# A transformer layer: mixer, top-4 routing, and 32 gated experts

A Trainium2 kernel in Tile, and a series of changes to it. Each change is traced through the code, then its result is given.

The kernel normalises and mixes 256 tokens, then routes each token to four of 32 experts. One-hot matmuls gather each expert's tokens into `xg`, up to 96 per expert, and `counts` holds how many each expert received. The expert loop runs on TensorE, ScalarE and VectorE inside `tc.If` blocks that pick a 32-row or a 64-row form plus a 32-row overflow, while the sync queue streams weights into rotating pieces. Results are added to `acc` for experts 0 to 30. For the last expert they accumulate in the PSUM banks `fin`, after `rare` has handled any expert with more than 96 tokens; slots and dependencies tracked per tile order all of this.

## The inputs

The reference program's inputs, by name, type and shape:

~~~text
x: float32 [1, 256, 1024]
c: float32 [1, 1024]
w_mod: float32 [1, 1024, 6144]
b_mod: float32 [1, 6144]
norm_pre_mix: float32 [1, 1024]
norm_post_mix: float32 [1, 1024]
w_in: float32 [1, 1024, 5632]
da_lambda_q1: float32 [1, 64]
da_lambda_k1: float32 [1, 64]
da_lambda_q2: float32 [1, 64]
da_lambda_k2: float32 [1, 64]
da_subln: float32 [1, 128]
hg_lb_logits: float32 [2, 512]
hg_norm: float32 [1, 128]
w_branch_a: float32 [1, 512, 1024]
w_branch_b: float32 [1, 512, 1024]
w_out: float32 [1, 1024, 1024]
norm_pre_ffn: float32 [1, 1024]
norm_post_ffn: float32 [1, 1024]
router_w: float32 [1, 1024, 32]
router_b: float32 [1, 32]
w_gate_up: float32 [1, 32, 1024, 2048]
b_gate_up: float32 [1, 32, 2048]
w_down: float32 [1, 32, 1024, 1024]
b_down: float32 [1, 32, 1024]
~~~

## The kernel

This version passes the check below. Parts that the changes do not touch are left out, as marked.

~~~python
import math
from collections import deque
from contextlib import ExitStack, nullcontext
import numpy as np
import concourse.bass as bass
import concourse.tile as tile
from concourse import mybir
from concourse.masks import make_identity
from concourse._compat import with_exitstack
F32 = mybir.dt.float32
F32R = mybir.dt.float32r
BF16 = mybir.dt.bfloat16
I32 = mybir.dt.int32
AF = mybir.ActivationFunctionType
ALU = mybir.AluOpType
AX = mybir.AxisListType
ET = mybir.EngineType
PSUM = bass.MemoryType.PSUM
P = 128
D = 1024
S = 256
KD = D // P
NT = S // P
NE = 32
TOPK = 4
DFF = 1024
H = 4
EPS = 1e-6
LIMIT = 7.0
ALPHA = 1.702
LAMBDA_INIT = 0.8 - 0.6 * math.exp(0.0)
CH = 64
C = 64
CA = 96
U = 32
EB = 2
BIG = 3.0e38
NA = 16
NM = 2
LASTS = 27
NEG = float(np.finfo(np.float32).min)
@with_exitstack
def kernel_body(ctx, tc, a, out):
    nc = tc.nc
    const = ctx.enter_context(tc.tile_pool(name="const", bufs=1, side="left"))
    arena = ctx.enter_context(tc.tile_pool(name="arena", bufs=1, side="left"))
    small = ctx.enter_context(tc.tile_pool(name="small", bufs=4, side="left"))
    lctx = ExitStack()
    late = lctx.enter_context(tc.tile_pool(name="late", bufs=1, side="right"))
    psa = ctx.enter_context(tc.tile_pool(name="psa", bufs=4, space=PSUM))
    psb = ctx.enter_context(tc.tile_pool(name="psb", bufs=2, space=PSUM))
    psc = ctx.enter_context(tc.tile_pool(name="psc", bufs=2, space=PSUM))
    def bank(pool, *shape):
        t = pool.tile([P, 512], F32, name="bank")
        if not shape:
            return t
        if len(shape) == 2:
            return t[:, : shape[0] * shape[1]].rearrange("p (a b) -> p a b", b=shape[1])
        return t[:, : shape[0]]
    piece = lambda i, dt=F32: (arena if i < NA else mo).tile([P, 2048], dt, name="piece", tag=f"ar{i}", bufs=1)
    held = {}
    def ar(i):
        if i not in held:
            held[i] = piece(i)
        return held[i]
    slots = deque()
    def use(*pieces):
        slots.clear()
        slots.extend(pieces)
    def chunk(src, *shape):
        v = part(spot(), 0, *shape)
        nc.sync.dma_start(v, src)
        return v
    def spot():
        slots.rotate(-1)
        return piece(slots[-1])
    def part(t, off, *shape):
        t = ar(t) if isinstance(t, int) else t
        v = t[:, off : off + int(np.prod(shape))]
        if len(shape) == 2:
            return v.rearrange("p (a b) -> p a b", b=shape[1])
        if len(shape) == 3:
            return v.rearrange("p (a b c) -> p a b c", b=shape[1], c=shape[2])
        return v
    ordered = {}
    def seq(engine, f):
        with tc.issue_after(ordered[engine].ins) if engine in ordered else nullcontext():
            ordered[engine] = f()
    V, A, T, G_ = "vector", "scalar", "tensor", "gpsimd"
    now = lambda engine, f: f()
    parts = deque((11, 12, 13))
    def split(v, n, m, order=False):
        hi = late.tile([P, 2048], F32R, name="hi", bufs=3).rearrange("p (a b) -> p a b", b=m)
        (seq if order else now)(A, lambda: nc.scalar.copy(hi, v))
        lo = piece(parts[0], F32R).rearrange("p (a b) -> p a b", b=m)
        parts.rotate(-1)
        (seq if order else now)(V, lambda: nc.vector.tensor_tensor(lo, v, hi.bitcast(F32), ALU.subtract))
        return hi, lo
    def split_between(v, m, before):
        hi = late.tile([P, 2048], F32R, name="hi", bufs=3).rearrange("p (a b) -> p a b", b=m)
        lo = piece(parts[0], F32R).rearrange("p (a b) -> p a b", b=m)
        parts.rotate(-1)
        for i in range(2):
            before(i)
            h = slice(2 * i, 2 * i + 2)
            seq(A, lambda: nc.scalar.copy(hi[:, h], v[:, h]))
            seq(V, lambda: nc.vector.tensor_tensor(lo[:, h], v[:, h], hi[:, h].bitcast(F32), ALU.subtract))
        return hi, lo
    def mm3(out, lhs, rhs, start, stop):
        (ah, al), (bh, bl) = lhs, rhs
        nc.tensor.matmul(out, ah, bh, start=start, stop=False, skip_group_check=True)
        nc.tensor.matmul(out, ah, bl, start=False, stop=False, skip_group_check=True)
        return nc.tensor.matmul(out, al, bh, start=False, stop=stop, skip_group_check=True)
    rows = lambda ap, r0, n: ap[r0 : r0 + n * P, :].rearrange("(k p) n -> p k n", p=P)
    as_rows = lambda ap: ap.rearrange("(r q) -> r q", q=P)
    one_row = lambda ap: ap.rearrange("(o q) -> o q", o=1)
    x = const.tile([P, NT, D], F32, name="x")
    nc.sync.dma_start(x, a["x"].rearrange("(t p) d -> p t d", p=P))
    crow = late.tile([KD, P], F32, name="crow")
    nc.sync.dma_start(crow, as_rows(a["c"]))
    vec = late.tile([P, P], F32, name="vec")
# ... lines 122 to 124 left out
    def mod_loads(h, between=()):
        ws, between = [], list(between)
        for i in range(KD // 2):
            w = part(piece(slots.popleft()), 0, 2, 2, 512)
            for m in range(2):
                nc.sync.dma_start(w[:, m], rows(a["w_mod"], 2 * P * i, 2)[:, :, 512 * (2 * m + h) : 512 * (2 * m + h + 1)])
                for r0, r1, n in between[:2]:
                    nc.sync.dma_start(vec[r0:r1], as_rows(a[n]))
                del between[:2]
            ws.append(w)
        return ws
    use(1, 4, 5, 6)
    mods = mod_loads(0, vec_rows)
    ident = const.tile([P, P], F32, name="ident")
    make_identity(nc, ident)
    mhalf = const.tile([P, 8], F32, name="mhalf")
    nc.gpsimd.memset(mhalf, -0.5)
    ones = late.tile([P, P], F32, name="ones")
    nc.gpsimd.memset(ones, 1.0)
    lower = late.tile([P, P], F32, name="lower")
    nc.gpsimd.affine_select(out=lower, in_=ones, pattern=[[1, P]], compare_op=ALU.is_gt, fill=0.0,
                            base=0, channel_multiplier=-1)
    iota = const.tile([P, S + CA], F32, name="iota")
    nc.gpsimd.iota(iota, pattern=[[1, S + CA]], base=1, channel_multiplier=0, allow_small_or_imprecise_dtypes=True)
    xn2 = const.tile([P, NT, D], F32, name="xn2")
    acc = const.tile([P, NT, D], F32, name="acc")
    gw2 = const.tile([P, KD], F32, name="gw2")
    s2 = late.tile([P, D], F32, name="s2")
    bgu = const.tile([96, 2 * DFF], BF16, name="bgu")
    sel = const.tile([96, NE], BF16, name="sel")
    cols = late.tile([P, P], F32, name="cols")
    modc = const.tile([P, 32], F32, name="modc")
    sa1 = late.tile([P, KD], F32, name="sa1")
    sa2 = const.tile([P, KD], F32, name="sa2")
    posm = const.tile([P, NT, NE], F32, name="posm")
    gates = const.tile([P, NT, NE], F32, name="gates")
    counts = const.tile([1, NE + 1], I32, name="counts")
    homes = {"s0": (0, 0), "s1": (0, 1024), "s3": (1, 0), "s7": (1, 1024), "s4": (7, 0), "s8": (7, 1024),
             "s2": (s2, 0), "sx0": (xn2[:, 0], 0), "sx1": (xn2[:, 1], 0), "s5": (acc[:, 0], 0), "s6": (acc[:, 1], 0)}
    home = lambda n, *shape: part(*homes[n], *shape)
    t4 = lambda n: home(n, H, S)
    turn = {}
    def rot(n, *shape):
        t, off, size, bufs = {"t0": (4, 0, 512, 2), "t1": (4, 1024, 512, 2), "t2": (5, 0, 512, 2), "at": (5, 1024, 256, 2)}[n]
        turn[n] = (turn.get(n, -1) + 1) % bufs
        return part(t, off + size * turn[n], *shape)
    def rstd_of(ss, n, dim):
        v = small.tile([P, 8], F32, name="rs_v")[:, :n]
        r = small.tile([P, 8], F32, name="rs_r")[:, :n]
        nc.vector.tensor_scalar(v, ss, 1.0 / dim, EPS, ALU.mult, ALU.add)
        nc.gpsimd.tensor_tensor(r, v, mhalf[:, :n], ALU.pow)
        return r
    def square_mean(junk, v, ms):
        return nc.scalar.activation(junk, v, AF.Square, scale=D**-0.5, accum_out=ms)
    def rstd_of_halves(ms, order=False):
        v = small.tile([P, 1], F32, name="rh_v")
        r = small.tile([P, 1], F32, name="rh_r")
        (seq if order else now)(V, lambda: nc.vector.scalar_tensor_tensor(v, ms[:, 0:1], EPS, ms[:, 1:2], ALU.add, ALU.add))
        nc.gpsimd.tensor_tensor(r, v, mhalf[:, 0:1], ALU.pow)
        return r
    pt = bank(psb, KD)
    nc.tensor.transpose(pt, crow, ident[0:KD, 0:KD])
    csil = late.tile([P, KD], F32, name="csil")
    first = nc.scalar.activation(csil, pt, AF.Sigmoid)
    nc.vector.tensor_tensor(csil, pt, csil, ALU.mult)
    csx = late.tile([P, KD, 32], F32, name="csx")
    nc.vector.tensor_copy(csx, csil.unsqueeze(2).to_broadcast([P, KD, 32]))
    ssx = late.tile([P, NT], F32, name="ssx")
    with tc.issue_after(first.ins):
        for t in range(NT):
            nc.scalar.activation(part(2, t * D, D), x[:, t], AF.Square, accum_out=ssx[:, t : t + 1])
# ... lines 196 to 199 left out
    def mod_part(pm, i, w):
        for j in range(4):
            last = nc.tensor.matmul(pm[32 * j : 32 * j + 32], csx[:, 2 * i + j % 2], w[:, j // 2, j % 2], start=i == 0, stop=i == KD // 2 - 1)
        return last
    def mod_half(h, pm):
        m = late.tile([P, 512], F32, name="modrow")
        seq(A, lambda: nc.scalar.copy(m, pm))
        ptm = bank(psb, 4, P)
        for i in range(4):
            seq(T, lambda: nc.tensor.transpose(ptm[:, i], m[:, i * P : (i + 1) * P], ident))
        src = ptm.rearrange("p i (m k r) -> p k m i r", m=2, k=2)[..., 0]
        of_half = lambda v: v.rearrange("p (m k) -> p m k", m=2)[:, :, 4 * h : 4 * h + 4]
        seq(V, lambda: nc.vector.tensor_tensor(of_half(modc[:, 0:16]), src[:, 0], of_half(b_sh1_sc1), ALU.add))
        seq(V, lambda: nc.vector.tensor_tensor(of_half(modc[:, 0:16]), of_half(modc[:, 0:16]), src[:, 1], ALU.add))
        ks = slice(4 * h, 4 * h + 4)
        seq(V, lambda: nc.vector.scalar_tensor_tensor(sa1[:, ks], sc1[:, ks], 1.0, npm[:, ks], ALU.add, ALU.mult))
    def transposed_cols(src, kp, pool):
        ph = bank(pool, 2, S)
        for k in range(2):
            for t in range(NT):
                nc.tensor.transpose(ph[:, k, t * P : (t + 1) * P], src[:, t, (2 * kp + k) * P : (2 * kp + k + 1) * P], ident)
        return ph
    hTh, hTl = (part(piece(i, F32R), 0, KD, S) for i in (14, 15))
    def normed(kp, ph, engine):
        f = late.tile([P, 512], F32, name="f", bufs=2).rearrange("p (k s) -> p k s", k=2)
        for i in range(2):
            ki = slice(2 * kp + i, 2 * kp + i + 1)
            if engine is A:
                seq(A, lambda: nc.scalar.activation(f[:, i], ph[:, i], AF.Identity, bias=sh1[:, ki], scale=sa1[:, ki]))
            else:
                seq(V, lambda: nc.vector.tensor_scalar(f[:, i], ph[:, i], sa1[:, ki], sh1[:, ki], ALU.mult, ALU.add))
        return f
    def normed_split(kp, f):
        ks = slice(2 * kp, 2 * kp + 2)
        seq(A, lambda: nc.scalar.copy(hTh[:, ks], f))
        seq(V, lambda: nc.vector.tensor_tensor(hTl[:, ks], f, hTh[:, ks].bitcast(F32), ALU.subtract))
    def win_chunk(i, kh):
        return chunk(rows(a["w_in"], 512 * kh, 4)[:, :, 512 * i : 512 * (i + 1)], 4, 512)
    def win_half(i, kh, order=False):
        return split(win_chunk(i, kh), 4, 512, order)
    def win(i, order=False):
        return [win_half(i, kh, order) for kh in range(2)]
    def proj(w):
        pp = [bank(psa) for t in range(NT)]
        for kh, (wh, wl) in enumerate(w):
            for t in range(NT):
                ts = slice(t * P, (t + 1) * P)
                for k in range(4):
                    K = 4 * kh + k
                    mm3(pp[t], (hTh[:, K, ts], hTl[:, K, ts]), (wh[:, k], wl[:, k]), K == 0, K == KD - 1)
        return pp
    def proj_T(pp, kh, w, hs=range(H), ks=range(4)):
        wh, wl = w
        for h in hs:
            hs = slice(h * P, (h + 1) * P)
            for k in ks:
                K = 4 * kh + k
                last = mm3(pp[h // 2][:, h % 2], (wh[:, k, hs], wl[:, k, hs]), (hTh[:, K], hTl[:, K]), K == 0 and h % 2 == 0, K == KD - 1)
        return last
# ... lines 259 to 266 left out
    subs = late.tile([P, 1], F32, name="subs")
    seq(V, lambda: nc.vector.tensor_scalar(subs, cols[:, 88:89], 1.0 - LAMBDA_INIT, None, ALU.mult))
    lbm = late.tile([P, H], F32, name="lbm")
    seq(V, lambda: nc.vector.tensor_tensor(lbm, cols[:, 80:84], cols[:, 84:88], ALU.max))
    lbd = late.tile([P, 2, H], F32, name="lbd")
    seq(V, lambda: nc.vector.tensor_tensor(lbd[:, 0], cols[:, 80:84], lbm, ALU.subtract))
    seq(V, lambda: nc.vector.tensor_tensor(lbd[:, 1], cols[:, 84:88], lbm, ALU.subtract))
    lbe = late.tile([P, 2, H], F32, name="lbe")
    seq(A, lambda: nc.scalar.activation(lbe, lbd, AF.Exp))
    lb = late.tile([P, H], F32, name="lb")
    olb = late.tile([P, H], F32, name="olb")
# ... lines 278 to 310 left out
    lamv = late.tile([P, 4, 64], F32, name="lamv")
    for i, n in enumerate(("da_lambda_q1", "da_lambda_q2", "da_lambda_k1", "da_lambda_k2")):
        nc.sync.dma_start(lamv[:, i], one_row(a[n]).to_broadcast([P, 64]))
    rope = late.tile([P, 2, NT, 64], F32, name="rope")
    nc.sync.dma_start(rope[:, 0], a["rope_cos"].rearrange("(t p) d -> p t d", p=P))
    nc.sync.dma_start(rope[:, 1], a["rope_sin"].rearrange("(t p) d -> p t d", p=P))
    rw = late.tile([P, KD, NE], F32, name="rw")
    nc.sync.dma_start(rw, a["router_w"].rearrange("(k p) e -> p k e", p=P))
    rb = late.tile([P, NE], F32, name="rb")
# ... lines 320 to 322 left out
    selr = late.tile([96, NE], F32, name="selr")
# ... lines 324 to 328 left out
    def vec_sum(c0, rest):
        ga = home("s8", D)
        def step(kk):
            w = chunk(rows(a["w_mod"], kk * 2 * P, 2)[:, :, c0 : c0 + D], 2, D)
            for k in range(2):
                c = csil[:, 2 * kk + k : 2 * kk + k + 1]
                if kk + k:
                    nc.vector.scalar_tensor_tensor(ga, w[:, k], c, ga, ALU.mult, ALU.add)
                else:
                    nc.vector.tensor_scalar(ga, w[:, k], c, None, ALU.mult)
        def last():
            if rest is gate1:
                return gate1(ga)
            pc = bank(psb, KD)
            for k in range(KD):
                nc.tensor.matmul(pc[:, k : k + 1], ga[:, k * P : (k + 1) * P], ones[:, 0:1], start=True, stop=True)
            rest(pc)
        return [lambda kk=kk: step(kk) for kk in range(KD // 2)] + [last]
    def rows_of(v, pool):
        banks = [bank(pool) for n in range(2)]
        for k in range(KD):
            nc.tensor.matmul(banks[k // 4][:, k % 4 * P : (k % 4 + 1) * P], v[:, k : k + 1].to_broadcast([P, P]), ident, start=True, stop=True)
        return banks
    sh2, sc2 = modc[:, 16:24], modc[:, 24:32]
    gw1 = home("s4", D)
    def shift(pc):
        nc.vector.tensor_tensor(sh2, pc, b_sh2, ALU.add)
    def scale(pc):
        nc.vector.tensor_tensor(sc2, pc, b_sc2, ALU.add)
        nc.vector.scalar_tensor_tensor(sa2, sc2, 1.0, npf, ALU.add, ALU.mult)
    def gate2(pc):
        nc.vector.tensor_tensor(gw2, pc, b_g2, ALU.add)
        nc.vector.tensor_tensor(gw2, gw2, npost2, ALU.mult)
    brow = late.tile([P, 512], F32, name="modrow")
    def gate1(ga):
        for n in range(2):
            ns = slice(512 * n, 512 * (n + 1))
            nc.vector.tensor_tensor(ga[32 * n : 32 * n + 1, ns], ga[32 * n : 32 * n + 1, ns], brow[32 * n : 32 * n + 1], ALU.add)
            pg = bank(psb)
            nc.tensor.matmul(pg, ones, ga[:, ns], start=True, stop=True)
            nc.vector.tensor_tensor(gw1[:, ns], pg, gw1[:, ns], ALU.mult)
    def gate1_loads():
        nc.sync.dma_start(gw1, one_row(a["norm_post_mix"]).to_broadcast([P, D]))
        for n in range(2):
            nc.sync.dma_start(brow[32 * n : 32 * n + 1], one_row(a["b_mod"][2 * D + 512 * n : 2 * D + 512 * (n + 1)]))
    side = deque(vec_sum(3 * D, shift) + vec_sum(4 * D, scale) + vec_sum(5 * D, gate2) + vec_sum(2 * D, gate1))
    def aside(n):
        for _ in range(min(n, len(side))):
            side.popleft()()
# ... lines 378 to 393 left out
    cm = late.tile([P, P], F32, name="cm")
# ... lines 395 to 420 left out
    lamp = late.tile([P, 2, 64], F32, name="lamp")
    nc.vector.tensor_tensor(lamp, lamv[:, 0:2], lamv[:, 2:4], ALU.mult)
    lams = late.tile([P, 4], F32, name="lams")
    nc.vector.tensor_reduce(lams[:, 0:2], lamp, AX.X, ALU.add)
    lame = late.tile([P, 4], F32, name="lame")
    nc.scalar.activation(lame[:, 0:2], lams[:, 0:2], AF.Exp)
    nlam = late.tile([P, 1], F32, name="nlam")
# ... lines 428 to 457 left out
    AT = home("s0", NT, H, P)
# ... lines 459 to 484 left out
    for b in range(NT):
        nk = (b + 1) * P
        pb = part(2, 0, H, 2 * nk).rearrange("p h (m s) -> p h m s", m=2) if b else home("s6", H, 2 * nk).rearrange("p h (m s) -> p h m s", m=2)
        sm = late.tile([P, H, 2], F32, name=f"sm{b}")
        for hp in range(2):
# ... lines 490 to 494 left out
            for m, ps in enumerate(both):
                nc.vector.memset(ps[0:CH, :, nk - CH : nk], NEG)
                nm = small.tile([P, 2], F32, name="nm")
# ... lines 498 to 502 left out
        ri = late.tile([P, H, 2], F32, name=f"ri{b}")
        nc.vector.reciprocal(ri, sm)
        cf = late.tile([P, H], F32, name=f"cf{b}")
# ... lines 506 to 512 left out
    def head_rstd(src):
        sq5 = rot("t1", 512)
        ss = small.tile([P, H], F32, name="ssb")
        nc.scalar.activation(sq5, src.rearrange("p h v -> p (h v)"), AF.Square)
        nc.vector.tensor_reduce(ss, sq5.rearrange("p (h v) -> p h v", h=H), AX.X, ALU.add)
        return rstd_of(ss, H, P)
# ... lines 519 to 538 left out
    def gate(i, dst, n):
        for t, pp in enumerate(proj(win(i))):
            nc.scalar.activation(dst[:, t, 512 * n : 512 * (n + 1)], pp, AF.Sigmoid)
# ... lines 542 to 560 left out
    def transposed_y(src, i, scale):
        dst = piece(i, F32R)
        dh, dl = part(dst, 0, H, S), part(dst, 1024, H, S)
        for t in range(NT):
# ... lines 565 to 568 left out
            f = late.tile([P, 512], F32, name="f", bufs=2).rearrange("p (h s) -> p h s", h=H)
# ... lines 570 to 610 left out
    junk = lambda: late.tile([P, 512], BF16, name="junk", bufs=2)
    my = late.tile([P, NT, 2], F32, name="my")
    mx = late.tile([P, NT, 2], F32, name="mx")
    def w_out_half(n):
        ns = slice(512 * n, 512 * (n + 1))
        wo = [split(chunk(rows(a["w_out"], 512 * kh, 4)[:, :, ns], 4, 512), 4, 512) for kh in range(2)]
        def times(t, ks):
            ts = slice(t * P, (t + 1) * P)
            for K in ks:
                wh, wl = wo[K // 4]
                last = mm3(py[t][n], (mTh[:, K, ts], mTl[:, K, ts]), (wh[:, K % 4], wl[:, K % 4]), K == 0, K == KD - 1)
            return last
        return times
    def square(t, n):
        return square_mean(junk(), py[t][n], my[:, t, n : n + 1])
    def gated(t, n):
        return nc.vector.tensor_tensor(py[t][n], py[t][n], gw1[:, 512 * n : 512 * (n + 1)], ALU.mult)
    rwm = late.tile([P, KD, NE], F32, name="rwm")
    lg, top = const.tile([P, NT, NE], F32, name="lg"), const.tile([P, NT, 8], F32, name="top")
    mask = const.tile([P, NT, NE], F32, name="mask")
    hT2 = [acc[:, t].rearrange("p (k s) -> p k s", k=KD) for t in range(NT)]
    def router_weights():
        nc.vector.tensor_tensor(rwm, rw, sa2.unsqueeze(2).to_broadcast([P, KD, NE]), ALU.mult)
        pl = bank(psb, NE)
        for k in range(KD):
            nc.tensor.matmul(pl, sh2[:, k : k + 1].to_broadcast([P, P]), rw[:, k], start=k == 0, stop=k == KD - 1)
        nc.vector.tensor_tensor(rb, pl, rb, ALU.add)
    def residual(t, n, r):
        ns = slice(512 * n, 512 * (n + 1))
        seq(V, lambda: nc.vector.scalar_tensor_tensor(x[:, t, ns], py[t][n], r, x[:, t, ns], ALU.mult, ALU.add))
        seq(A, lambda: square_mean(junk(), x[:, t, ns], mx[:, t, n : n + 1]))
    def rstd(ms):
        r = small.tile([P, 1], F32, name="rh_r")
        v = small.tile([P, 1], F32, name="rh_v")
        seq(V, lambda: nc.vector.scalar_tensor_tensor(v, ms[:, 0:1], EPS, ms[:, 1:2], ALU.add, ALU.add))
        nc.gpsimd.tensor_tensor(r, v, mhalf[:, 0:1], ALU.pow)
        return r
    def transposed_x(t, n):
        ph = bank(psc, 4, P)
        for k in range(4):
            seq(T, lambda: nc.tensor.transpose(ph[:, k], x[:, t, (4 * n + k) * P : (4 * n + k + 1) * P], ident))
        return ph
    def logits(t, between=lambda k: None):
        pl = bank(psb, NE)
        for k in range(KD):
            between(k)
            seq(T, lambda: nc.tensor.matmul(pl, hT2[t][:, k], rwm[:, k], start=k == 0, stop=k == KD - 1))
        return pl
    def largest(t, pl, r2):
        seq(V, lambda: nc.vector.scalar_tensor_tensor(lg[:, t], pl, r2, rb, ALU.mult, ALU.add))
        seq(V, lambda: nc.vector.max(top[:, t], lg[:, t]))
        seq(V, lambda: nc.vector.memset(top[:, t, TOPK:8], BIG))
        rep = late.tile([P, NE], F32, name="rep", bufs=2)
        seq(V, lambda: nc.vector.match_replace(rep, top[:, t], lg[:, t], -BIG))
        seq(V, lambda: nc.vector.tensor_tensor(mask[:, t], rep, lg[:, t], ALU.not_equal))
    def slots_of(t):
        pr = bank(psb, NE)
        if t:
            nc.tensor.matmul(pr, ones, mask[:, 0], start=True, stop=False)
        seq(T, lambda: nc.tensor.matmul(pr, lower, mask[:, t], start=t == 0, stop=True))
        return pr
    times = w_out_half(0)
# ... lines 673 to 703 left out
    pr0 = []
    pl1 = logits(1, lambda k: pr0.append(slots_of(0)) if k == 6 else None)
    put = lambda t, pr: seq(V, lambda: nc.vector.scalar_tensor_tensor(posm[:, t], pr, 1.0, mask[:, t], ALU.add, ALU.mult))
    put(0, pr0[0])
    largest(1, pl1, r21)
    put(1, slots_of(1))
    prc = bank(psb, NE)
    for t in range(NT):
        seq(T, lambda: nc.tensor.matmul(prc, ones, mask[:, t], start=t == 0, stop=t == NT - 1))
    def count():
        seq(V, lambda: nc.vector.tensor_copy(counts[:, 0:NE], prc[0:1]))
        seq(V, lambda: nc.vector.tensor_reduce(counts[:, NE : NE + 1], prc[0:1], AX.X, ALU.max))
    def softmax():
        for t in range(NT):
            nv = small.tile([P, 1], F32, name="nv")
            nc.vector.tensor_scalar(nv, top[:, t, 0:1], -1.0, None, ALU.mult)
            ex = small.tile([P, NE], F32, name="ex", bufs=2)
            nc.scalar.activation(ex, lg[:, t], AF.Exp, bias=nv)
            nc.vector.tensor_tensor(ex, ex, mask[:, t], ALU.mult)
            gs = small.tile([P, 1], F32, name="gs")
            nc.vector.tensor_reduce(gs, ex, AX.X, ALU.add)
            nc.vector.reciprocal(gs, gs)
            nc.vector.tensor_scalar(gates[:, t], ex, gs, None, ALU.mult)
# ... lines 727 to 729 left out
    mo = ctx.enter_context(tc.tile_pool(name="mo", bufs=2, side="right", reuse_waits="tile"))
    for i in range(NM):
        slots.insert(8 + i, NA + i)
    nc.gpsimd.memset(acc, 0.0)
    def down_bias():
        p = spot()[0:NE]
        bdn, gT = part(p, 0, D), part(p, D, S)
        nc.sync.dma_start(bdn, a["b_down"])
        def turn():
            pg = bank(psc, S)
            for t in range(NT):
                last = nc.tensor.transpose(pg[0:NE, t * P : (t + 1) * P], gates[:, t], ident)
            nc.scalar.copy(gT, pg[0:NE])
            return last
        def add(t, n):
            ns = slice(512 * n, 512 * (n + 1))
            pc = bank(psc)
            last = nc.tensor.matmul(pc, gT[:, t * P : (t + 1) * P], bdn[:, ns], start=True, stop=True)
            nc.vector.tensor_tensor(acc[:, t, ns], acc[:, t, ns], pc, ALU.add)
            return last
        return [turn] + [lambda t=t, n=n: add(t, n) for t in range(NT) for n in range(2)]
    def slot_is(oh, t, e0, ne, s0, n):
        return nc.vector.tensor_tensor(oh, iota[:, None, s0 : s0 + n].to_broadcast([P, ne, n]),
                                       posm[:, t, e0 : e0 + ne].unsqueeze(2).to_broadcast([P, ne, n]), ALU.is_equal)
    def onehot(e0, ne, s0, n):
        oh = mo.tile([P, NT, EB, CA], F32, name="oh")
        oh = oh.rearrange("p t e c -> p t (e c)")[:, :, : ne * n].rearrange("p t (e c) -> p t e c", c=n)
        for t in range(NT):
            slot_is(oh[:, t], t, e0, ne, s0, n)
        return oh.rearrange("p t e c -> p t (e c)")
    def gathered(ph, xg, kp, cs):
        k = 2 * kp
        nc.scalar.activation(xg[:, k, cs], ph[:, 0], AF.Identity, bias=sh2[:, k : k + 1], scale=sa2[:, k : k + 1])
        nc.vector.tensor_scalar(xg[:, k + 1, cs], ph[:, 1], sa2[:, k + 1 : k + 2], sh2[:, k + 1 : k + 2], ALU.mult, ALU.add)
    def gather(oh, xg, kp, c0=0, c1=None, pool=psc):
        cs = slice(c0, c1 or oh.shape[2])
        ph = bank(pool, 2, cs.stop - c0)
        for j in range(2):
            k = 2 * kp + j
            for t in range(NT):
                last = nc.tensor.matmul(ph[:, j], xn2[:, t, k * P : (k + 1) * P], oh[:, t, cs], start=t == 0, stop=t == NT - 1)
        gathered(ph, xg, kp, cs)
        return last
    def gather_batch(e0):
        xg = mo.tile([P, KD, EB * CA], F32, name="xg")
        oh = onehot(e0, EB, 0, CA)
        return xg, [lambda kp=kp: gather(oh, xg, kp) for kp in range(KD // 2)]
    def swiglu(g, u, s):
        nc.vector.tensor_scalar(g, g, LIMIT, None, ALU.min)
        nc.scalar.activation(s, g, AF.Sigmoid, scale=ALPHA)
        nc.vector.tensor_scalar(u, u, LIMIT, -LIMIT, ALU.min, ALU.max)
        nc.vector.tensor_tensor(s, g, s, ALU.mult)
        nc.vector.scalar_tensor_tensor(s, u, 1.0, s, ALU.add, ALU.mult)
        return s
    quarter = lambda v, q: v.rearrange("p (h q c) -> p h q c", h=2, q=4)[:, :, q]
    halves = lambda v: v.rearrange("p (h c) -> p h c", h=2)
    def bias(e, out, m, of):
        nc.tensor.matmul(out, sel[:, e : e + 1].to_broadcast([96, m]), of, start=True, stop=False, skip_group_check=True)
    def gate_up_64(e, pg, pu, xg, wg, ks):
        places = [(pg, 0), (pg, C), (pu, 0), (pu, C)]
        if ks[0] == 0:
            for q, (pp, r) in enumerate(places):
                bias(e, pp[r : r + C], C, bgu[:, 512 * q : 512 * (q + 1)])
        for k in ks:
            for q, (pp, r) in enumerate(places):
                nc.tensor.matmul(pp[r : r + C], xg[:, k, :C], wg[k][:, 0, 512 * q : 512 * (q + 1)],
                                 start=False, stop=k == KD - 1, skip_group_check=True)
    def gate_up_32(e, po, xg, wg, ks, s0):
        if ks[0] == 0:
            for q in range(4):
                bias(e, halves(po[U * q : U * q + U]), U, quarter(bgu, q))
        for k in ks:
            for q in range(4):
                nc.tensor.matmul(halves(po[U * q : U * q + U]), xg[:, k, s0 : s0 + U], quarter(wg[k][:, 0], q),
                                 start=False, stop=k == KD - 1, skip_group_check=True)
    def transposed(act, at, n, pt=None):
        pt = bank(psb, n, P) if pt is None else pt
        for j in range(n):
            nc.tensor.transpose(pt[:, j], act[:, j * P : (j + 1) * P], ident)
        for h in range(2):
            (nc.vector.tensor_copy if h else nc.scalar.copy)(at[:, h * n // 2 : (h + 1) * n // 2], pt[:, h * n // 2 : (h + 1) * n // 2])
    def down_64(at, wd, py):
        for kk in range(KD):
            half, j = divmod(kk, 4)
            for n in range(2):
                nc.tensor.matmul(py[C * n : C * n + C], at[:, j, C * half : C * half + C], wd[kk // 2][:, kk % 2, 512 * n : 512 * (n + 1)],
                                 start=kk == 0, stop=kk == KD - 1, skip_group_check=True)
    def down_32(at, wd, py):
        for kk in range(KD):
            q, j = divmod(kk, 2)
            for c in range(4):
                nc.tensor.matmul(py[U * c : U * c + U, 0:256], at[:, j, U * q : U * q + U], wd[kk // 2][:, kk % 2, 256 * c : 256 * (c + 1)],
                                 start=kk == 0, stop=kk == KD - 1, skip_group_check=True)
    def weigh(gd, i, t, s0):
        nc.vector.tensor_scalar(gd, iota[:, None, s0 : s0 + gd.shape[2]].to_broadcast(list(gd.shape)), posm[:, t, i : i + 1], gates[:, t, i : i + 1],
                                ALU.is_equal, ALU.mult)
    def weights(e, gd, s0, n):
        for t in range(NT):
            weigh(gd[:, t].rearrange("p (z c) -> p z c", c=n), e, t, s0)
    def turned(gd, gt, pt):
        for t in range(NT):
            nc.tensor.transpose(pt[:, t * P : (t + 1) * P], gd[:, t], ident)
        nc.scalar.copy(gt, pt[:, :S])
    def combine(gt, y, n):
        pcs = [bank((psc, psb)[c // 2], NT, 256) for c in range(4)]
        order = range(4) if n == U else (0, 2, 1, 3)
        for t in range(NT):
            for c in order:
                r, w = (U * c, 0) if n == U else (C * (c // 2), 256 * (c % 2))
                nc.tensor.matmul(pcs[c][:, t], gt[r : r + n, t * P : (t + 1) * P], y[r : r + n, w : w + 256], start=True, stop=True)
        for c in order:
            cs = slice(256 * c, 256 * (c + 1))
            nc.vector.tensor_tensor(acc[:, :, cs], acc[:, :, cs], pcs[c], ALU.add)
    def combine_into(fin, gt, y):
        for t in range(NT):
            for h in range(2):
                hs = slice(C * h, C * h + C)
                nc.tensor.matmul(fin[t][h], gt[hs, t * P : (t + 1) * P], y[hs], start=False, stop=True, skip_group_check=True)
    def out_of(at, wd, n, y, gd, gt, fin, pt):
        apart = fin is not None and n == U
        if apart:
            nc.vector.memset(y, 0.0)
        py = bank(psb)
        turned(gd, gt, bank(psc) if pt is None else pt)
        (down_64 if n == C else down_32)(at, wd, py)
        if apart:
            for c in range(4):
                rs, cs = slice(U * c, U * c + U), slice(256 * (c % 2), 256 * (c % 2) + 256)
                (nc.vector.tensor_copy if c % 2 else nc.scalar.copy)(y[rs, cs], py[rs, 0:256])
        else:
            w = 512 if n == C else 256
            nc.scalar.copy(y[:, : w // 2], py[:, : w // 2])
            nc.vector.tensor_copy(y[:, w // 2 : w], py[:, w // 2 : w])
        combine(gt, y, n) if fin is None else combine_into(fin, gt, y)
    def rest_of(e, s0, fin, pp):
        xr = mo.tile([P, KD, EB * CA], F32, name="xg")
        oh = onehot(e, 1, s0, P)
        for kp in range(KD // 2):
            gather(oh, xr, kp, pool=psb)
        wg = [chunk(rows(a["w_gate_up"][e], P * k, 1), 1, 2 * DFF) for k in range(KD)]
        wd = [chunk(rows(a["w_down"][e], 2 * P * i, 2), 2, D) for i in range(4)]
        p = spot()
        at, gt, s = part(p, 0, 2, 4, P), part(p, 2 * 4 * P, S), part(p, 2 * 4 * P + S, 512)
        for h in range(2):
            for i in range(2):
                ns = slice(1024 * i + 512 * h, 1024 * i + 512 * h + 512)
                nc.tensor.matmul(pp[i], sel[:, e : e + 1].to_broadcast([96, P]), bgu[:, ns], start=True, stop=False)
                for k in range(KD):
                    nc.tensor.matmul(pp[i], xr[:, k, :P], wg[k][:, 0, ns], start=False, stop=k == KD - 1)
            transposed(swiglu(*pp, s), at[:, h], 4)
        gd = mo.tile([P, 512], F32, name="y", bufs=1)
        pt = bank(psb, S)
        for t in range(NT):
            gv = gd[:, t * P : (t + 1) * P]
            weigh(gv.unsqueeze(1), e, t, s0)
            nc.tensor.transpose(pt[:, t * P : (t + 1) * P], gv, ident)
        nc.scalar.copy(gt, pt)
        for n in range(2):
            ns = slice(512 * n, 512 * (n + 1))
            py = bank(psb)
            for kk in range(KD):
                nc.tensor.matmul(py, at[:, kk // 4, kk % 4], wd[kk // 2][:, kk % 2, ns], start=kk == 0, stop=kk == KD - 1)
            nc.scalar.copy(s, py)
            for t in range(NT):
                nc.tensor.matmul(fin[t][n], gt[:, t * P : (t + 1) * P], s, start=False, stop=True, skip_group_check=True)
    def rare(fin, spare):
        for _ in range(4):
            slots.pop()
        engines = [ET.PE, ET.Activation, ET.DVE, ET.SP]
        with tc.If(nc.values_load(counts[0:1, NE : NE + 1], engines=engines, min_val=0, max_val=S) > CA):
            for e in range(NE):
                cnt = nc.values_load(counts[0:1, e : e + 1], engines=engines, min_val=0, max_val=S)
                with tc.If(cnt > CA):
                    rest_of(e, CA, fin, spare)
                    with tc.If(cnt > CA + P):
                        rest_of(e, CA + P, fin, spare)
    xg = mo.tile([P, KD, EB * CA], F32, name="xg")
    oh = mo.tile([P, NT, EB, CA], F32, name="oh")
    for t in range(NT):
        seq(V, lambda: slot_is(oh[:, t], t, 0, EB, 0, CA))
    count()
    oh = oh.rearrange("p t e c -> p t (e c)")
    ph = [bank((psc, psb)[kp % 2], 2, CA) for kp in range(KD // 2)]
    for t in range(NT):
        for k in range(KD):
            seq(T, lambda: nc.tensor.matmul(ph[k // 2][:, k % 2], xn2[:, t, k * P : (k + 1) * P], oh[:, t, 0:CA], start=t == k % 2 == 0,
                                            stop=t == NT - 1, skip_group_check=True))
    for kp in range(KD // 2):
        gathered(ph[kp], xg, kp, slice(0, CA))
    first = [lambda kp=kp: gather(oh, xg, kp, CA) for kp in range(KD // 2)]
    softmax()
    def load(e):
        engines = [ET.PE, ET.Activation, ET.DVE]
        ins, (cnt,) = nc.values_load_multi_w_load_instructions(counts[0:1, e : e + 1], engines=engines, min_val=0, max_val=S,
                                                               skip_runtime_bounds_check_because="a sum of 256 zeros and ones")
        for i in ins:
            tc.keep_in_program_order(i)
        return cnt
    after = load(0)
    fin = pt = None
    for e in range(NE):
        j = e % EB
        cnt = after
        wg = [chunk(rows(a["w_gate_up"][e], P * k, 1), 1, 2 * DFF) for k in range(KD)]
        if e == LASTS:
            w2 = part(piece(slots.popleft()), 0, 2, 512)
            for n, pr in enumerate(rows_of(gw2, psc)):
                nc.scalar.copy(w2[:, n], pr)
        if j == 0:
            xgn, todo = gather_batch(e + EB) if e + EB < NE else (None, [])
            fill = (first if e == 0 else []) + todo[:2]
        elif e < NE - 1:
            fill = todo[2:] + (down_bias() if e == LASTS else [])
        xe = xg[:, :, j * CA : (j + 1) * CA]
        pg, pu, po = bank(psa), bank(psa), bank(psa)
        act = mo.tile([P, 512], F32, name="s", bufs=1)
        so = mo.tile([P, 256], F32, name="so", bufs=1)
        gd = mo.tile([P, NT, P], F32, name="gd", bufs=1)
        gdo = mo.tile([P, NT, P], F32, name="gdo", bufs=1)
        for ks in (range(4), range(4, KD)):
            with tc.If(cnt > U) as many:
                gate_up_64(e, pg, pu, xe, wg, ks)
                with tc.If(cnt > C):
                    gate_up_32(e, po, xe, wg, ks, C)
                if ks[0]:
                    swiglu(pg, pu, act)
                    weights(e, gd, 0, C)
                    with tc.If(cnt > C):
                        swiglu(po[:, :256], po[:, 256:], so)
                        weights(e, gdo, C, U)
            with many.Else():
                gate_up_32(e, pg, xe, wg, ks, 0)
                if ks[0]:
                    swiglu(pg[:, :256], pg[:, 256:], act[:, :256])
                    weights(e, gd, 0, U)
        if e == NE - 1:
            fin = [[bank(psc), bank(psc)], [bank(psa), bank(psa)]]
            def before(t, n):
                return nc.tensor.matmul(fin[t][n], ident, acc[:, t, 512 * n : 512 * (n + 1)], start=True, stop=False, skip_group_check=True)
            fill = [lambda t=t, n=n: before(t, n) for t in range(NT) for n in range(2)]
        for g in fill:
            g()
        if e < NE - 1:
            after = load(e + 1)
        wd = [chunk(rows(a["w_down"][e], 2 * P * i, 2), 2, D) for i in range(4)]
        if e == NE - 1:
            spare = [bank(psa), bank(psa)]
            rare(fin, spare)
            pt = spare[0]
        at = mo.tile([P, 4, P], F32, name="actT", bufs=1)
        y, gt = mo.tile([P, 512], F32, name="y", bufs=1), mo.tile([P, S], F32, name="gt", bufs=1)
        with tc.If(cnt > U) as many:
            transposed(act, at, 4)
            out_of(at, wd, C, y, gd, gt, fin, pt)
            with tc.If(cnt > C):
                transposed(so, at[:, 0:2], 2)
                out_of(at[:, 0:2], wd, U, y, gdo, gt, fin, pt)
        with many.Else():
            transposed(act[:, :256], at[:, 0:2], 2)
            out_of(at[:, 0:2], wd, U, y, gd, gt, fin, pt)
        if j == EB - 1:
            xg = xgn
    def mean(t):
        sq = mo.tile([P, 512], BF16, name="fsq", tag="oh")
        ss = small.tile([P, 2], F32, name="fss")
        for n in range(2):
            square_mean(sq, fin[t][n], ss[:, n : n + 1])
            seq(V, lambda: nc.vector.tensor_tensor(acc[:, t, 512 * n : 512 * (n + 1)], fin[t][n], w2[:, n], ALU.mult))
            yield
        yield rstd_of_halves(ss, True)
    def finish(t, n, r):
        ns = slice(512 * n, 512 * (n + 1))
        seq(V, lambda: nc.vector.scalar_tensor_tensor(x[:, t, ns], acc[:, t, ns], r, x[:, t, ns], ALU.mult, ALU.add))
        nc.sync.dma_start(out[t * P : (t + 1) * P, ns], x[:, t, ns])
    m0, m1 = mean(0), mean(1)
    next(m0), next(m0)
# ... lines 1006 to 1013 left out
def _rope_tables():
    pos = np.arange(S, dtype=np.float32)
    inv = np.float32(10000.0) ** (-np.arange(0, 64, 2, dtype=np.float32) / np.float32(64))
    ang = (pos[:, None] * inv[None, :].astype(np.float32)).astype(np.float32)
    cos, sin = np.cos(ang).astype(np.float32), np.sin(ang).astype(np.float32)
    return np.concatenate([cos, cos], axis=1), np.concatenate([-sin, sin], axis=1)
_SHAPES = {
# ... lines 1021 to 1026 left out
def kernel(**inputs):
    import concourse.bacc as _bacc
    import concourse.tile as _tile
    from concourse.bass_utils import run_bass_kernel_spmd as _run
    nc = _bacc.Bacc("TRN2", target_bir_lowering=False, num_devices=1)
    arrays, args = {}, {}
    host = {n: np.ascontiguousarray(inputs[n]).reshape(s) for n, s in _SHAPES.items()}
    host["rope_cos"], host["rope_sin"] = _rope_tables()
    for n, v in host.items():
        arrays[f"in_{n}_dram"] = v
        args[n] = nc.dram_tensor(f"in_{n}_dram", v.shape, mybir.dt.from_np(v.dtype), kind="ExternalInput").ap()
    out = nc.dram_tensor("out_0_dram", (S, D), F32, kind="ExternalOutput").ap()
    with _tile.TileContext(nc) as tc:
        kernel_body(tc, args, out)
    r = _run(nc, [arrays], core_ids=[0])
    return r.results[0]["out_0_dram"].reshape(1, S, D)
~~~

## The check

Each version is built for the chip and then run in the instruction-level simulator with its race detector on. The run must end, and the outputs must be finite and agree with the reference within bounds. A version can fail by a data race (a PSUM bank conflict among them), a semaphore race, a deadlock, NaN or inf, wrong values, a read of memory that it has not written, or a refusal by the build. The simulator fills memory that was never written with NaN and refuses most reads of bytes that still belong to an earlier tile. Tile gives a tile its slot at its first write; tiles of one tag take their slots in the order in which the code first writes them, while other ready work may be reordered; a deadlock over slots is found when the kernel is built.

## Change 1, to the kernel above

~~~diff
--- before.py
+++ after.py
@@ -877,10 +877,10 @@
                 for k in range(KD):
                     nc.tensor.matmul(pp[i], xr[:, k, :P], wg[k][:, 0, ns], start=False, stop=k == KD - 1)
             transposed(swiglu(*pp, s), at[:, h], 4)
-        gd = mo.tile([P, 512], F32, name="y", bufs=1)
+        gd = mo.tile([P, NT, 3, C], F32, name="gd", bufs=1)
         pt = bank(psb, S)
         for t in range(NT):
-            gv = gd[:, t * P : (t + 1) * P]
+            gv = gd[:, t, 0:2].rearrange("p z c -> p (z c)")
             weigh(gv.unsqueeze(1), e, t, s0)
             nc.tensor.transpose(pt[:, t * P : (t + 1) * P], gv, ident)
         nc.scalar.copy(gt, pt)
@@ -929,7 +929,7 @@
     fin = pt = None
     for e in range(NE):
         j = e % EB
-        cnt = after
+        cnt = load(e)
         wg = [chunk(rows(a["w_gate_up"][e], P * k, 1), 1, 2 * DFF) for k in range(KD)]
         if e == LASTS:
             w2 = part(piece(slots.popleft()), 0, 2, 512)
~~~

The change moves the weight tile `gd` of `rest_of` from tag "y" to a [P, NT, 3, C] tile of tag "gd", and takes `cnt` from a fresh `load(e)` while `after` is still loaded. Two things are to be checked: whether the one "gd" slot is free when `rest_of` first writes it inside `rare`, and whether the additional `load(e)` leaves `cnt` holding `counts[e]` at every `tc.If`.

At expert 31, `weights(e, gd, 0, C)` or `weights(e, gd, 0, U)` in the second pass over `ks` is the first write of `gd = mo.tile([P, NT, P], F32, name="gd", bufs=1)`. That tile then holds the only slot of tag "gd". Its last reader is `turned(gd, gt, bank(psc) if pt is None else pt)` in `out_of`, which the code reaches after `rare(fin, spare)`. The new tile in `rest_of` has the same tag and is first written by `weigh` inside the `tc.If` of `rare`. That conditional is scheduled as one unit, so all of it needs the slot first.

The final `out_of` cannot go ahead of `rare`. Its `pt = spare[0]` is the bank that `rest_of` fills as `pp[0]`, and both add into `fin`. So `rare` waits for the slot, the slot waits for `turned`, and `turned` waits for `rare`: two tiles, one slot. The build finds this whatever the counts are.

`load(e)` reads `counts[0:1, e : e + 1]` ahead of every test of expert e, so `cnt` is right; `after` is only left unused. The circle over "gd" remains.

Verdict: it deadlocks.

Result: the version deadlocked.

~~~text
DeadlockException: Deadlock detected!
Tile gd_13658 (needed by I-13526, BassTileConditionalBlock from kernel.py::899) is waiting for a slot of tag 'gd' (without tag= or offset=, a tile's tag is its name) of pool 'mo' (bufs=1); all of that tag's slots are held by gd_13359.
If the tiles on a line above must be live at the same time, raise bufs= for their tag or give some of them another tag.
  line 1039, in kernel: with _tile.TileContext(nc) as tc:
~~~

## Change 2, to the kernel above

~~~diff
--- before.py
+++ after.py
@@ -877,10 +877,10 @@
                 for k in range(KD):
                     nc.tensor.matmul(pp[i], xr[:, k, :P], wg[k][:, 0, ns], start=False, stop=k == KD - 1)
             transposed(swiglu(*pp, s), at[:, h], 4)
-        gd = mo.tile([P, 512], F32, name="y", bufs=1)
+        gd = mo.tile([P, NT, 3, C], F32, name="gd", bufs=1)
         pt = bank(psb, S)
         for t in range(NT):
-            gv = gd[:, t * P : (t + 1) * P]
+            gv = gd[:, t, 0:2].rearrange("p z c -> p (z c)")
             weigh(gv.unsqueeze(1), e, t, s0)
             nc.tensor.transpose(pt[:, t * P : (t + 1) * P], gv, ident)
         nc.scalar.copy(gt, pt)
~~~

The change gives `gd` in `rest_of` the tag "gd" and shape [P, NT, 3, C] in place of tag "y", and takes `gv` from its first two C-wide blocks. Two things are to be checked: whether `gv` spans exactly the P contiguous columns that `weigh` writes and the transpose reads, and whether the single "gd" slot is available to `rest_of` when `rare` runs before the last `out_of`.

`gd[:, t, 0:2]` covers two blocks of `C` = 64 columns, 128 contiguous columns starting at 192 * t, and the rearrange joins them to a width of `P`. `weigh(gv.unsqueeze(1), e, t, s0)` fills them from 128 columns of `iota`; with `s0` at most 96 + 128 = 224 it ends at column 352, the full width of `iota`. The transpose reads the same 128 columns. The span is right.

Tag "gd" has `bufs=1`. At expert 31, `weights` writes that expert's `gd` in the second pass over `ks` and takes the slot. It is read by `turned` in expert 31's `out_of`, which follows `rare(fin, spare)`. Inside `rare`, `rest_of` now needs a second "gd" tile, and the enclosing `tc.If` is scheduled as one unit, so that conditional waits for the slot.

The slot comes free only after `turned`. The block holding `turned` writes `pt = spare[0]` and `fin`, both written earlier in the code by `rest_of`, so it must follow `rare`. Each waits for the other and the schedule cannot be completed.

Verdict: it deadlocks.

Result: the version deadlocked.

~~~text
DeadlockException: Deadlock detected!
Tile gd_13498 (needed by I-13366, BassTileConditionalBlock from kernel.py::899) is waiting for a slot of tag 'gd' (without tag= or offset=, a tile's tag is its name) of pool 'mo' (bufs=1); all of that tag's slots are held by gd_13199.
If the tiles on a line above must be live at the same time, raise bufs= for their tag or give some of them another tag.
  line 1039, in kernel: with _tile.TileContext(nc) as tc:
~~~

## Change 3, to the kernel above

~~~diff
--- before.py
+++ after.py
@@ -918,18 +918,11 @@
         gathered(ph[kp], xg, kp, slice(0, CA))
     first = [lambda kp=kp: gather(oh, xg, kp, CA) for kp in range(KD // 2)]
     softmax()
-    def load(e):
-        engines = [ET.PE, ET.Activation, ET.DVE]
-        ins, (cnt,) = nc.values_load_multi_w_load_instructions(counts[0:1, e : e + 1], engines=engines, min_val=0, max_val=S,
-                                                               skip_runtime_bounds_check_because="a sum of 256 zeros and ones")
-        for i in ins:
-            tc.keep_in_program_order(i)
-        return cnt
-    after = load(0)
+    load = lambda e: nc.values_load(counts[0:1, e : e + 1], engines=[ET.PE, ET.Activation, ET.DVE], min_val=0, max_val=S)
     fin = pt = None
     for e in range(NE):
         j = e % EB
-        cnt = after
+        cnt = load(e)
         wg = [chunk(rows(a["w_gate_up"][e], P * k, 1), 1, 2 * DFF) for k in range(KD)]
         if e == LASTS:
             w2 = part(piece(slots.popleft()), 0, 2, 512)
@@ -969,8 +962,6 @@
             fill = [lambda t=t, n=n: before(t, n) for t in range(NT) for n in range(2)]
         for g in fill:
             g()
-        if e < NE - 1:
-            after = load(e + 1)
         wd = [chunk(rows(a["w_down"][e], 2 * P * i, 2), 2, D) for i in range(4)]
         if e == NE - 1:
             spare = [bank(psa), bank(psa)]
~~~

The change replaces the pinned, one-expert-ahead `load` by a plain `nc.values_load` with its bounds check, called at the top of each iteration. Two things are to be checked: whether `cnt` holds `counts[e]` on all three engines at every `tc.If` of expert `e`, and whether the loads, no longer under `tc.keep_in_program_order`, can be scheduled among `fill` and the blocks without a deadlock.

`counts` is filled by `count()` on VectorE, ahead of `softmax()` and of every load in the loop. `cnt = load(e)` stands at the top of iteration e and reads `counts[0:1, e : e + 1]`; the loop body, printed in full, only reads `counts`. Wherever a load is placed after `count()`, it therefore returns the same number. Outside `rare`, which loads its own values, all tests of expert e use this one `cnt`, and the next `load` is traced after the last of them. The engines named are PE, Activation and DVE, and the bodies of those tests issue only matmuls, transposes, ScalarE copies and activations, and VectorE operations. The bounds check asks for 0 to 256, and a count sums a 0 or 1 over 256 tokens.

A load waits on `count()` and takes no slot of `mo`, `psa`, `psb` or `psc`. The blocks wait on the load; the load waits on no block and no `fill` instruction for data. Without the pin it has fewer ordering edges, and `count()`, on which it waits, stands ahead of the loop and waits on nothing in it, so no circle can pass through it. `rare` already calls `nc.values_load` in this form.

Verdict: it passes the check.

Result: the version passed the check.

## Change 4, to the kernel above

This one passes the check and is taken as given; some later changes start from it.

~~~diff
--- before.py
+++ after.py
@@ -38,6 +38,7 @@
 NA = 16
 NM = 2
 LASTS = 27
+NOSYNC = mybir.DependencyInfo(mybir.DependencyClass.NoSync, mybir.DependencyReason.DATA)
 NEG = float(np.finfo(np.float32).min)
 @with_exitstack
 def kernel_body(ctx, tc, a, out):
~~~

## Change 5, on top of change 3

~~~diff
--- before.py
+++ after.py
@@ -831,15 +831,17 @@
             nc.tensor.transpose(pt[:, t * P : (t + 1) * P], gd[:, t], ident)
         nc.scalar.copy(gt, pt[:, :S])
     def combine(gt, y, n):
-        pcs = [bank((psc, psb)[c // 2], NT, 256) for c in range(4)]
-        order = range(4) if n == U else (0, 2, 1, 3)
-        for t in range(NT):
-            for c in order:
-                r, w = (U * c, 0) if n == U else (C * (c // 2), 256 * (c % 2))
-                nc.tensor.matmul(pcs[c][:, t], gt[r : r + n, t * P : (t + 1) * P], y[r : r + n, w : w + 256], start=True, stop=True)
-        for c in order:
+        for c in range(4):
+            pc = bank((psc, psb)[c // 2], NT, 256)
             cs = slice(256 * c, 256 * (c + 1))
-            nc.vector.tensor_tensor(acc[:, :, cs], acc[:, :, cs], pcs[c], ALU.add)
+            if n == U:
+                rs, src = slice(U * c, U * c + U), y[U * c : U * c + U, 0:256]
+            else:
+                h = c // 2
+                rs, src = slice(C * h, C * h + C), y[C * h : C * h + C, 256 * (c % 2) : 256 * (c % 2) + 256]
+            for t in range(NT):
+                nc.tensor.matmul(pc[:, t], gt[rs, t * P : (t + 1) * P], src, start=True, stop=True)
+            nc.vector.tensor_tensor(acc[:, :, cs], acc[:, :, cs], pc, ALU.add)
     def combine_into(fin, gt, y):
         for t in range(NT):
             for h in range(2):
~~~

The change rewrites `combine` to take one PSUM bank per column block, run both token tiles' matmuls into it and add it to `acc` before the next block. Two things are to be checked: whether `rs` and `src` pick, for both values of `n`, the rows of `gt` and columns of `y` matching `cs`, and whether each `pc` finds a free bank in `psc` or `psb`.

`down_32` leaves output columns 256 * c onward in rows 32 * c of `py`, columns 0 to 255, and `y` copies them. The `U` case reads `y[U * c : U * c + U, 0:256]`. `weights` repeats the 32 slots four times across 128 columns, so rows 32 * c of `gt` hold the same slots. For `C`, `down_64` leaves columns 512 * h in rows 64 * h; with h = c // 2 and offset 256 * (c % 2) the block starts at 256 * c. Both cases match `cs`.

Each `pc` is 2 * 256 fp32, one bank; blocks 0 and 1 come from `psc`, 2 and 3 from `psb`, two slots each. Earlier holders are banks of `fill` or of an earlier `combine`, each read by the step that fills it, the bank of `turned`, read by the copy into `gt`, and the banks of `transposed` and `py`, read by copies into `at` and `y`. All those reads precede this `combine` in the code, and each `pc` is read by the add that follows its matmuls. Every slot wait points backward.

By the Trainium skill's page "PSUM — Partial Sum Buffer", the second `start=True` in a bank clears bits, not data, so the first token tile's half stays intact for the add.

Verdict: it passes the check.

Result: the version passed the check.

## Change 6, on top of change 4

~~~diff
--- before.py
+++ after.py
@@ -926,6 +926,19 @@
         for i in ins:
             tc.keep_in_program_order(i)
         return cnt
+    turns = []
+    def step(ins):
+        if turns:
+            tc.add_manual_dep(ins, turns[-1].name, NOSYNC, reason="order")
+        turns.append(ins)
+    def in_turn(f):
+        here = nc.cur_bb.bb.instructions
+        n = len(here)
+        out = f()
+        for i in list(here)[n:]:
+            if i.engine == ET.PE:
+                step(i)
+        return out
     after = load(0)
     fin = pt = None
     for e in range(NE):
@@ -955,23 +968,27 @@
                 if ks[0]:
                     swiglu(pg, pu, act)
                     weights(e, gd, 0, C)
-                    with tc.If(cnt > C):
-                        swiglu(po[:, :256], po[:, 256:], so)
-                        weights(e, gdo, C, U)
             with many.Else():
                 gate_up_32(e, pg, xe, wg, ks, 0)
                 if ks[0]:
                     swiglu(pg[:, :256], pg[:, 256:], act[:, :256])
                     weights(e, gd, 0, U)
+            step(many.cond_inst)
+            with tc.If(cnt > C) as more:
+                gate_up_32(e, po, xe, wg, ks, C)
+                if ks[0]:
+                    swiglu(po[:, :256], po[:, 256:], so)
+                    weights(e, gdo, C, U)
+            step(more.cond_inst)
         if e == NE - 1:
             fin = [[bank(psc), bank(psc)], [bank(psa), bank(psa)]]
             def before(t, n):
                 return nc.tensor.matmul(fin[t][n], ident, acc[:, t, 512 * n : 512 * (n + 1)], start=True, stop=False, skip_group_check=True)
             fill = [lambda t=t, n=n: before(t, n) for t in range(NT) for n in range(2)]
         for g in fill:
-            g()
+            in_turn(g)
         if e < NE - 1:
-            after = load(e + 1)
+            after = in_turn(lambda: load(e + 1))
         wd = [chunk(rows(a["w_down"][e], 2 * P * i, 2), 2, D) for i in range(4)]
         if e == NE - 1:
             spare = [bank(psa), bank(psa)]
@@ -988,6 +1005,11 @@
         with many.Else():
             transposed(act[:, :256], at[:, 0:2], 2)
             out_of(at[:, 0:2], wd, U, y, gd, gt, fin, pt)
+        step(many.cond_inst)
+        with tc.If(cnt > C) as more:
+            transposed(so, at[:, 0:2], 2)
+            out_of(at[:, 0:2], wd, U, y, gdo, gt, fin, pt)
+        step(more.cond_inst)
         if j == EB - 1:
             xg = xgn
     def mean(t):
~~~

The change adds separate `tc.If(cnt > C)` blocks after the `many` blocks, moves the overflow `swiglu` and `weights` there, and chains PE work with `step` and `in_turn`. Two things are to be checked: whether each overflow contribution enters `po` and `acc` exactly once when `cnt > C`, and whether the NoSync chain through `turns` agrees with every data and slot dependency.

The nested `gate_up_32(e, po, xe, wg, ks, C)` stays in the `many` block, and the new `more` block makes the same call. Take an expert with `cnt > C`. In the first pass both calls issue `bias` with `start=True` over all 512 columns of each quadrant of `po`. By the Trainium skill's page "PSUM — Partial Sum Buffer", that clears the bits and overwrites, so `po` ends with the bias and k = 0 to 3 once. In the second pass `ks[0]` is 4 and no `bias` runs: the nested call adds k = 4 to 7 with `start=False`, and `more` adds them again. `swiglu` builds `so` from a sum in which half of K counts twice.

The output side doubles too. The last `many` still holds `out_of(at[:, 0:2], wd, U, y, gdo, gt, fin, pt)`, and the final `more` repeats it, so `acc`, or `fin` at expert 31, receives the overflow twice.

Each edge in `turns` runs from a later traced instruction to an earlier one, as data dependencies and the slot waits here do, so the chain schedules. It removes none of the duplicates, and tokens in slots 65 to 96 come out wrong.

Verdict: it gives wrong values.

Result: the version gave wrong values.

~~~text
output 0 (1, 256, 1024): relative error 1.091e-01 (under 2e-2 is asked for); farthest at (0, 245, 113): -0.2854766845703125 for -6.197774887084961
~~~

## Change 7, on top of change 4

~~~diff
--- before.py
+++ after.py
@@ -926,6 +926,19 @@
         for i in ins:
             tc.keep_in_program_order(i)
         return cnt
+    turns = []
+    def step(ins):
+        if turns:
+            tc.add_manual_dep(ins, turns[-1].name, NOSYNC, reason="order")
+        turns.append(ins)
+    def in_turn(f):
+        here = nc.cur_bb.bb.instructions
+        n = len(here)
+        out = f()
+        for i in list(here)[n:]:
+            if i.engine == ET.PE:
+                step(i)
+        return out
     after = load(0)
     fin = pt = None
     for e in range(NE):
@@ -950,28 +963,30 @@
         for ks in (range(4), range(4, KD)):
             with tc.If(cnt > U) as many:
                 gate_up_64(e, pg, pu, xe, wg, ks)
-                with tc.If(cnt > C):
-                    gate_up_32(e, po, xe, wg, ks, C)
                 if ks[0]:
                     swiglu(pg, pu, act)
                     weights(e, gd, 0, C)
-                    with tc.If(cnt > C):
-                        swiglu(po[:, :256], po[:, 256:], so)
-                        weights(e, gdo, C, U)
             with many.Else():
                 gate_up_32(e, pg, xe, wg, ks, 0)
                 if ks[0]:
                     swiglu(pg[:, :256], pg[:, 256:], act[:, :256])
                     weights(e, gd, 0, U)
+            step(many.cond_inst)
+            with tc.If(cnt > C) as more:
+                gate_up_32(e, po, xe, wg, ks, C)
+                if ks[0]:
+                    swiglu(po[:, :256], po[:, 256:], so)
+                    weights(e, gdo, C, U)
+            step(more.cond_inst)
         if e == NE - 1:
             fin = [[bank(psc), bank(psc)], [bank(psa), bank(psa)]]
             def before(t, n):
                 return nc.tensor.matmul(fin[t][n], ident, acc[:, t, 512 * n : 512 * (n + 1)], start=True, stop=False, skip_group_check=True)
             fill = [lambda t=t, n=n: before(t, n) for t in range(NT) for n in range(2)]
         for g in fill:
-            g()
+            in_turn(g)
         if e < NE - 1:
-            after = load(e + 1)
+            after = in_turn(lambda: load(e + 1))
         wd = [chunk(rows(a["w_down"][e], 2 * P * i, 2), 2, D) for i in range(4)]
         if e == NE - 1:
             spare = [bank(psa), bank(psa)]
@@ -982,12 +997,14 @@
         with tc.If(cnt > U) as many:
             transposed(act, at, 4)
             out_of(at, wd, C, y, gd, gt, fin, pt)
-            with tc.If(cnt > C):
-                transposed(so, at[:, 0:2], 2)
-                out_of(at[:, 0:2], wd, U, y, gdo, gt, fin, pt)
         with many.Else():
             transposed(act[:, :256], at[:, 0:2], 2)
             out_of(at[:, 0:2], wd, U, y, gd, gt, fin, pt)
+        step(many.cond_inst)
+        with tc.If(cnt > C) as more:
+            transposed(so, at[:, 0:2], 2)
+            out_of(at[:, 0:2], wd, U, y, gdo, gt, fin, pt)
+        step(more.cond_inst)
         if j == EB - 1:
             xg = xgn
     def mean(t):
~~~

The change moves the overflow work from nested conditionals into separate `tc.If(cnt > C)` blocks after `many`, and chains PE instructions and conditionals through `step` and `in_turn`. Two things are to be checked: whether the NoSync edges in `turns` form no cycle with data and slot dependencies, and whether `at`, `y` and `gt` are fully read by the first `out_of` before the separate block rewrites them.

`step` records an edge from its argument to `turns[-1]`, which was traced before it. Per expert the chain is `many` and `more` for k = 0 to 3, both again for k = 4 to 7, the PE instructions of `fill` and `load(e + 1)`, then the last `many` and `more`. Slot waits run backward as well: `pg`, `pu` and `po` are last read by the `swiglu` calls ahead of `fill`, while `act`, `so`, `gd` and `gdo` are last read in the final two blocks, ahead of the next expert's writes. `rare` uses tag "y" before expert 31's `y` is first written. With every edge pointing back in the code, no cycle exists.

The first `out_of` reads `at` in `down_64` or `down_32`, and `y` and `gt` in `combine` or `combine_into`. The final `more` rewrites the same three tiles, so write-after-read dependencies are tracked and get semaphores; the NoSync edges replace none of them.

The overflow is complete: the first `more` gives `po` the bias and k = 0 to 3, the second adds k = 4 to 7, and one `out_of` adds the result.

Verdict: it passes the check.

Result: the version passed the check.

## Change 8, on top of change 7

~~~diff
--- before.py
+++ after.py
@@ -963,6 +963,8 @@
         for ks in (range(4), range(4, KD)):
             with tc.If(cnt > U) as many:
                 gate_up_64(e, pg, pu, xe, wg, ks)
+                with tc.If(cnt > C):
+                    gate_up_32(e, po, xe, wg, ks, C)
                 if ks[0]:
                     swiglu(pg, pu, act)
                     weights(e, gd, 0, C)
~~~

The change inserts a nested `tc.If(cnt > C)` that calls `gate_up_32` on `po` inside the `many` block, ahead of the separate `more` block. Two things are to be checked: whether `po` holds each K slice's product exactly once when `swiglu` reads it, and whether the `bias` matmuls with `start=True` clear only bits of `po` that no still-needed partial sum relies on.

For an expert with `cnt > C`, `gate_up_32` on `po` is now reached twice per pass: nested in `many`, and in `more`. Each call covers four k and four quadrants, 16 matmuls with `start=False`. In the second pass `ks` is 4 to 7, so `if ks[0] == 0:` skips `bias`, and nothing resets `po` between the two calls. The nested call adds k = 4 to 7 to the sum, and `more` adds the same products again. When `swiglu(po[:, :256], po[:, 256:], so)` reads the bank, it holds the bias, k = 0 to 3 once and k = 4 to 7 twice.

The first pass does no lasting damage. The repeated `bias` writes all 512 columns of quadrant q with `start=True`; the Trainium skill's page "PSUM — Partial Sum Buffer" limits the clearing to that bank and quadrant. It discards only the nested call's sums, which `more` then rebuilds in full; `pg` and `pu` are other banks.

So `so` is computed from wrong gate and up values, and `out_of` adds that to the output of every token in slots 65 to 96 of such an expert.

Verdict: it gives wrong values.

Result: the version gave wrong values.

~~~text
output 0 (1, 256, 1024): relative error 7.433e-02 (under 2e-2 is asked for); farthest at (0, 235, 543): -1.298365831375122 for 2.8197789192199707
~~~
